# A change to a kernel

A Trainium2 kernel in Tile. Each change is traced through the code before it is run; then its result is given, and at the end why.

## The inputs

From the reference program:

~~~python
D_MODEL = 1024
BATCH = 1
SEQ = 1024
DEPTH = 2
N_MEM = 256
D_MAIN = D_MODEL
N_POOL_GROUPS = 4
POOL_WINDOWS = (2, 4, 8, 16)
POOL_GROUP = D_MAIN // N_POOL_GROUPS
FOX_HEADS = 16
FOX_HEAD_DIM = D_MAIN // FOX_HEADS
MEM_HEADS = 4
MEM_HEAD_DIM = 128
D_MEM = MEM_HEADS * MEM_HEAD_DIM
D_MIX = D_MAIN + D_MEM
D_IN = 2 * D_MIX
N_A = DEPTH // 2
N_B = DEPTH - N_A
Q_BLOCK = 128
ALPHA = (2 * DEPTH) ** 0.25
BETA = (8 * DEPTH) ** -0.25
LN_EPS = 1e-5
DEPTH_2 = 1
MIX_WIDTH = D_MODEL
GMLP_WIDTH = MIX_WIDTH // 2
RWKV_WIDTH = MIX_WIDTH - GMLP_WIDTH
HEAD_DIM = 64
GMLP_HEADS = GMLP_WIDTH // HEAD_DIM
RWKV_HEADS = RWKV_WIDTH // HEAD_DIM
CHUNK = 128
DECAY_LORA = 32
ICLR_LORA = 32
GATE_LORA = 96
RWKV_PROJ = 3 * RWKV_WIDTH + DECAY_LORA + ICLR_LORA + GATE_LORA
IN_WIDTH = 2 * GMLP_WIDTH + RWKV_PROJ
N_GROUPS = 4
EXPERTS_PER_GROUP = 8
N_EXPERTS = N_GROUPS * EXPERTS_PER_GROUP
TOP_K = 2
EXPERT_HIDDEN = 512
MOE_BLOCK = 128
RMS_EPS = 1e-6
GN_EPS = 64e-5
def setup_inputs(seed=0):
    out = dict(first_inputs(seed))
    for name, value in second_inputs(seed + 1).items():
        if name != "x":
            out[name + "_2"] = value
    return out
def setup_inputs(seed=0):
    import zlib
    import numpy as np
    out = dict(_drawn_inputs(seed))
    spreads = {}
    factors = {'mem': 2.888,
     'w_mem_kv': 2.747,
     'pool_scale': 3.359,
     'ada_b_2': 4.137,
     'norm1_g_2': 3.245,
     'gmlp_ln_w_2': 8.0,
     'gmlp_ln_b_2': 8.0,
     'gmlp_bs_2': 3.234,
     'rwkv_w2_2': 8.0,
     'rwkv_k_k_2': 21.809,
     'rwkv_k_a_2': 4.827,
     'rwkv_gn_w_2': 8.0,
     'rwkv_gn_b_2': 39.903,
     'norm2_g_2': 3.248,
     'router_group_b_2': 8.0,
     'router_expert_b_2': 25.15}
    for name, (base, spread) in spreads.items():
        noise = np.random.default_rng([zlib.crc32(name.encode()), seed]).standard_normal(out[name].shape)
        drawn = base * np.exp(spread * noise) if base else spread * noise
        out[name] = __import__('jax').numpy.asarray(drawn.astype(out[name].dtype))
    for name, factor in factors.items():
        out[name] = (out[name] * factor).astype(out[name].dtype)
    return out
~~~

## The kernel

This version passes the check below. Parts that the changes do not touch are left out, as marked.

~~~python
from contextlib import ExitStack
import numpy as np
import concourse.bass as bass
import concourse.tile as tile
from concourse import mybir
F32 = mybir.dt.float32
F32R = mybir.dt.float32r
BF16 = mybir.dt.bfloat16
I32 = mybir.dt.int32
AF = mybir.ActivationFunctionType
ALU = mybir.AluOpType
AX = mybir.AxisListType
PSUM = bass.MemoryType.PSUM
DRAM = bass.MemoryType.DRAM
S = 1024
D = 1024
NT = S // 128
KD = D // 128
ALPHA = 4.0 ** 0.25
# ... lines 20 to 23 left out
FOX_H = 16
# ... lines 25 to 27 left out
class Prog:
# ... lines 29 to 33 left out
        self.items = []
# ... lines 35 to 39 left out
    def pool(self, name, bufs=1, space=None, right=False):
        st = ExitStack()
        kw = {"reuse_waits": "tile", "side": "right" if right else "left"} if space is None else {"space": space}
# ... lines 43 to 45 left out
    def store(self, dst, src):
        self.later.append((self.item + self.lag, dst, src))
    def flush(self, upto=None):
        while self.later and (upto is None or self.later[0][0] <= upto):
            _, dst, src = self.later.pop(0)
            self.nc.sync.dma_start(dst, src)
# ... lines 52 to 55 left out
    def add(self, fn, *specs):
        self.items.append((fn, specs))
    def fence(self, n=0):
        self.items.append((None, n))
    def emit(self):
        specs, fences = [], []
        for fn, ss in self.items:
            if fn is None:
                fences.append(len(specs))
# ... lines 65 to 67 left out
        fences.append(n)
# ... lines 69 to 78 left out
        def split_one():
# ... lines 80 to 82 left out
            ap, cols, eng, *scale = specs[split]
            r = raws.pop(split)[:, :cols]
            if scale:
                row = scale[0]()
                rv = r.rearrange("p (k n) -> p k n", n=512)
                self.nc.gpsimd.tensor_tensor(rv, rv, row.unsqueeze(1).to_broadcast([128, cols // 512, 512]), ALU.mult)
            h = self.hl.tile([128, 1024], F32R, name="wh", tag="wh")[:, :cols]
            l = self.hl.tile([128, 1024], F32R, name="wl", tag="wl")[:, :cols]
            p = ap.shape[0]
            self.nc.scalar.copy(h[:p], r[:p])
# ... lines 93 to 96 left out
        for fn, ss in self.items:
# ... lines 98 to 117 left out
        self.items = []
    def mm3(self, ps, ah, al, bh, bl, start, stop):
        mm = self.nc.tensor.matmul
        mm(ps, ah, bh, start=start, stop=False)
        mm(ps, ah, bl, start=False, stop=False)
        mm(ps, al, bh, start=False, stop=stop)
    def split(self, h, l, src, eng="v"):
        self.nc.scalar.copy(h, src)
        e = self.nc.gpsimd if eng == "g" else self.nc.vector
        e.tensor_tensor(l, src, h.bitcast(F32), ALU.subtract)
    def bank(self):
        return self.ps1.tile([128, 512], F32, name="mm", tag="mm")
    def banks2(self):
        return self.ps2.tile([128, 1024], F32, name="at", tag="at")
    def weave(self, dense, side, per=1):
        k = 0
        for d, (fn, specs) in enumerate(dense):
            self.add(fn, *specs)
            c = 0
            while k < len(side) and side[k][0] <= d and c < per:
                self.add(side[k][1])
                k += 1
                c += 1
        for s in side[k:]:
            self.add(s[1])
    def setup(self):
# ... lines 144 to 153 left out
        self.small = self.pool("small", 4)
# ... lines 155 to 157 left out
        self.ident = c.tile([128, 128], F32, name="ident")
# ... lines 159 to 161 left out
        nc.gpsimd.affine_select(self.ident, ones, pattern=[[1, 128]], base=0, channel_multiplier=-1,
# ... lines 163 to 165 left out
        self.dram = self.pool("dram", 1, DRAM)
        self.x1d = self.dram.tile([S, D], F32, name="x1d")
        self.x2d = self.dram.tile([S, D], F32, name="x2d")
# ... lines 169 to 173 left out
    def load_xt(self, src, j):
        if j < KD:
            h, q = divmod(j, 4)
            t = self.ld.tile([128, 1024], F32, name="ld", tag="ld", bufs=6)
            self.lds[j] = tv = t.rearrange("p (k n) -> p k n", k=2)
            self.nc.sync.dma_start(tv, src[:, 2 * q:2 * q + 2, h * 512:(h + 1) * 512])
    def split_xt(self, j):
        h, q = divmod(j, 4)
        self.split(self.xh[h][:, 2 * q:2 * q + 2], self.xl[h][:, 2 * q:2 * q + 2], self.lds.pop(j))
    def proj(self, spec, evac, M=128):
        hold = {}
        def half(h):
            wh, wl = hold["w"]
            ps = self.bank()[:M]
            for k in range(KD):
                self.mm3(ps, wh[:, k], wl[:, k], self.xh[h][:, k], self.xl[h][:, k], k == 0, k == KD - 1)
            evac(h, ps)
        def first(w):
            hold["w"] = [t.rearrange("p (k n) -> p k n", k=KD) for t in w]
            half(0)
        return [(first, [spec]), (lambda: half(1), [])]
    def mem_kv(self, first, between):
        nc = self.nc
        self.kvd = self.dram.tile([128, 4, 1024], F32, name="kvd")
# ... lines 198 to 210 left out
        def mk(l, h, wt):
            wh, wl = [t.rearrange("p (k n) -> p k n", k=KD) for t in wt]
            ps = self.bank()[:, :NM]
            for k in range(KD):
                self.mm3(ps, wh[:, k], wl[:, k], self.memh[:, k], self.meml[:, k], k == 0, k == KD - 1)
            s = slice(h * NM, (h + 1) * NM)
            self.split(w[l][:, 0, s], w[l][:, 1, s], ps)
        hold = {}
        def mv(l, c, wt):
            wh, wl = [t.rearrange("p (k n) -> p k n", k=2) for t in wt]
            if c == 0:
                hold["ps"] = [self.bank() for _ in range(2)]
            for m in range(2):
                for j in range(2):
                    k = 2 * c + j
                    s = slice(m * 128, (m + 1) * 128)
                    self.mm3(hold["ps"][m], self.memh[:, k, s], self.meml[:, k, s], wh[:, j], wl[:, j],
                             k == 0, k == KD - 1)
            if c == 3:
                for m in range(2):
                    s = slice(m * 512, (m + 1) * 512)
                    self.split(w[l][:, 2, s], w[l][:, 3, s], hold["ps"][m])
# ... lines 233 to 236 left out
        for l in range(2):
            for c in range(8):
# ... lines 239 to 242 left out
                if n == 0:
                    self.add(first)
# ... lines 245 to 254 left out
    def mem_attention(self, l):
        nc = self.nc
        scale = 128.0 ** -0.5
        q, sg, P, PT = {}, {}, {}, {}
# ... lines 259 to 269 left out
        def logits(u):
# ... lines 271 to 273 left out
            for t in range(4):
                s = slice(t * 128, (t + 1) * 128)
                self.mm3(ps[:, t], qh[:, s], ql[:, s], self.mkh[:, hd], self.mkl[:, hd], True, True)
            st = self.small.tile([128, 16], F32, name="mst", tag="mst")
            nc.vector.reduce_max(st[:, 0:4], ps, axis=AX.X)
            nc.vector.tensor_scalar(st[:, 4:8], st[:, 0:4], -scale, None, ALU.mult)
            p = self.mp.tile([128, 4, NM], F32, name="P", tag="P", bufs=2)
            for t in range(4):
                nc.scalar.activation(p[:, t], ps[:, t], AF.Exp, bias=st[:, 4 + t:5 + t], scale=scale,
                                     accum_out=st[:, 8 + t:9 + t])
            nc.vector.reciprocal(st[:, 12:16], st[:, 8:12])
            for t in range(4):
                nc.vector.tensor_scalar(p[:, t], p[:, t], st[:, 12 + t:13 + t], None, ALU.mult)
            P[u] = p
        def turn(u):
            p = P.pop(u)
            ps = self.banks2().rearrange("p (m s) -> p m s", m=2)
            for m in range(2):
                for t in range(4):
                    nc.tensor.transpose(ps[:, m, t * 128:(t + 1) * 128], p[:, t, m * 128:(m + 1) * 128], self.ident)
# ... lines 294 to 296 left out
            PT[u] = (th, tl)
        def values(u):
            hd, h = u
            th, tl = PT.pop(u)
            ps = self.bank()
            for m in range(2):
                s = slice(hd * 128, (hd + 1) * 128)
                self.mm3(ps, self.mvh[:, m, s], self.mvl[:, m, s], th[:, m], tl[:, m], m == 0, m == 1)
            if h == 0:
                if hd == 0:
                    self.ymem = []
                self.ymem.append(self.y_tile())
            self.y_out(self.mp, self.ymem[hd], h, ps, 0.5, sg.pop(u))
        dense = []
        for hd in range(MEM_H):
            dense += self.proj((self.i["w_in"][l, 8 + hd], 1024, "g"), q_evac(hd))
            dense += self.proj((self.i["w_in"][l, 20 + hd], 1024, "g"), g_evac(hd))
        units = [(hd, h) for hd in range(MEM_H) for h in range(2)]
        side = []
        for n in range(len(units) + 2):
            fs = []
            if n < len(units):
                fs.append(lambda u=units[n]: logits(u))
            if 0 <= n - 1 < len(units):
                fs.append(lambda u=units[n - 1]: turn(u))
            if 0 <= n - 2 < len(units):
                fs.append(lambda u=units[n - 2]: values(u))
            hd, h = units[min(n, len(units) - 1)]
            side.append((4 * hd + 2 * h + 1, lambda fs=fs: [f() for f in fs]))
        dense[1:3] = dense[2:0:-1]
        return dense, side
    def silu2(self, pool, ps, bufs):
        nc = self.nc
        sg = pool.tile([128, 512], F32, name="sg", tag="sg", bufs=bufs)
        nc.scalar.activation(sg, ps, AF.Tanh, scale=0.5)
        nc.vector.scalar_tensor_tensor(sg, sg, 1.0, ps, op0=ALU.add, op1=ALU.mult)
        return sg
    def y_tile(self):
        return (self.yp.tile([128, 1024], F32R, name="yh", tag="yh"),
                self.yp.tile([128, 1024], F32R, name="yl", tag="yl"))
    def y_out(self, pool, y, h, ps, scale, sg):
        t = pool.tile([128, 512], F32, name="y32", tag="y32", bufs=1)
        self.nc.vector.scalar_tensor_tensor(t, ps, scale, sg, op0=ALU.mult, op1=ALU.mult)
        c = slice(h * 512, (h + 1) * 512)
        self.split(y[0][:, c], y[1][:, c], t, "g")
    def out_group(self, wname, l, g, ys, first, last=None, row=None):
        nc = self.nc
        hold = {}
        def quantum(i, half):
            ps = self.bank()
            for k in range(4):
                wh, wl = hold[half][k // 2]
                yh, yl = ys()[k]
                s = slice(i * 128, (i + 1) * 128)
                self.mm3(ps, yh[:, s], yl[:, s], wh[:, k % 2], wl[:, k % 2], k == 0, k == 3)
            r = self.r[i][:, half * 512:(half + 1) * 512]
            if first:
                nc.vector.scalar_tensor_tensor(r, r, ALPHA, ps, op0=ALU.mult, op1=ALU.add)
            else:
                nc.vector.tensor_tensor(r, ps, r, ALU.add)
            if last is not None and half == 1:
                last(i)
        def start(i, half, w0, w1):
            hold[half] = [[t.rearrange("p (k n) -> p k n", k=2) for t in w] for w in (w0, w1)]
            quantum(i, half)
        def item(i, half):
            if i:
                return (lambda: quantum(i, half), [])
            ap = self.i[wname][l, g, half] if l is not None else self.i[wname][g, half]
            ex = [] if row is None else [lambda: row()[:, half * 512:(half + 1) * 512]]
            return (lambda w0, w1: start(i, half, w0, w1), [(ap[0], 1024, "g", *ex), (ap[1], 1024, "g", *ex)])
        if last is None:
            return [item(i, half) for half in range(2) for i in range(NT)]
# ... lines 370 to 375 stand in the diff
        todo += [(n - 0.5, 0, it[0], it[1]) for n, it in enumerate(items)]
        todo += [(len(items) + 1.2 + 2 * n, 0, it[0], it[1]) for n, it in enumerate(more)]
        for n, _, f, specs in sorted(todo, key=lambda t: t[:2]):
            if n == len(items) - 2.5:
                self.add(f, *specs)
                self.fence(2)
            else:
                self.add(f, *specs)
    def cumsum(self, out, x, keep, tot):
        V = self.nc.vector
        runs = lambda t: t.rearrange("p (a b) -> p a b", b=32)
        V.memset(keep, 1.0)
        V.memset(runs(keep)[:, :, 0:1], 0.0)
        V.tensor_tensor_scan(out, keep, x, 0.0, op0=ALU.mult, op1=ALU.add)
        V.memset(tot, 0.0)
        V.tensor_tensor_scan(tot[:, 1:], runs(keep)[:, :, 1], runs(out)[:, :, 31], 0.0, op0=ALU.mult, op1=ALU.add)
        V.tensor_tensor(runs(out), runs(out), tot[:, :32].unsqueeze(2).to_broadcast([tot.shape[0], 32, 32]), ALU.add)
    def row(self, pool, src, name):
        t = pool.tile([128, src.shape[-1]], F32, name=name)
        self.nc.sync.dma_start(t, bass.AP(tensor=src.tensor, offset=src.offset, ap=[[0, 128], [1, src.shape[-1]]]))
# ... lines 396 to 398 left out
    def layer_norm(self, i):
        nc = self.nc
        r = self.r[i]
        st = self.small.tile([128, 18], F32, name="lst", tag="lst")
# ... lines 403 to 410 left out
    def norm_unit(self, i):
        r, st = self.r[i], self.lst[i]
        self.nc.scalar.activation(r, r, AF.Identity, bias=st[:, 17:18], scale=st[:, 15:16])
# ... lines 414 to 417 left out
    def turn_rows(self, i, src):
        nc = self.nc
        h, o = divmod(i, 4)
        s = slice(o * 128, (o + 1) * 128)
        ps = self.banks2().rearrange("p (k t) -> p k t", k=KD)
        for k in range(KD):
            nc.tensor.transpose(ps[:, k], src[:, k * 128:(k + 1) * 128], self.ident)
        self.split(self.xh[h][:, :, s], self.xl[h][:, :, s], ps)
    def layer0(self):
# ... lines 427 to 460 left out
        ymem = lambda: self.ymem
        U, PM, SG = {}, {}, {}
        self.ymain = {}
        def u_evac(g, j):
            w = W[g]
            def f(h, ps):
# ... lines 467 to 472 left out
                nc.scalar.copy(u[:, 16:], ps)
# ... lines 474 to 496 left out
        def mix(g, w):
            wh, wl = [t.rearrange("p (k n) -> p k n", k=2) for t in w]
            for j in range(2):
                self.ymain[2 * g + j] = self.y_tile()
            for h in range(2):
                for j in range(2):
                    y = self.ymain[2 * g + j]
                    ph, pl = PM[g, h]
                    ps = self.bank()
                    s = slice(j * 128, (j + 1) * 128)
                    for k in range(2):
                        self.mm3(ps, wh[:, k, s], wl[:, k, s], ph[:, k], pl[:, k], k == 0, k == 1)
                    c = 2 * g + j
                    self.y_out(self.pg, y, h, ps, self.psc[:, c:c + 1], SG.pop((g, j, h)))
        def ug(g):
            it = []
            for j in range(2):
                it += self.proj((self.i["w_in"][0, 2 * g + j], 1024, "g"), u_evac(g, j))
            for j in range(2):
                it += self.proj((self.i["w_in"][0, 12 + 2 * g + j], 1024, "g"), g_evac(g, j))
            return it
# ... lines 518 to 520 left out
        L = u[0] + self.out_group("w_out", 0, 0, ymem, True) + [mixitem(0)] + u[1] + [mixitem(1)] + u[2][:2]
        L += self.out_group("w_out", 0, 1, lambda: [self.ymain[k] for k in range(4)], False)
        L += u[2][2:] + [mixitem(2)] + u[3] + [mixitem(3)]
        for it in L:
            self.add(it[0], *it[1])
# ... lines 526 to 533 left out
        d, self.side = self.mem_attention(1)
        self.first, self.rest = d[:2], d[2:]
        def scale(i):
            self.norm_scale(i)
            self.store(self.x1d[i * 128:(i + 1) * 128], self.r[i])
        og = self.out_group("w_out", 0, 2, lambda: [self.ymain[k] for k in range(4, 8)], False, self.layer_norm)
        self.out_rows(og, [(1, self.norm_unit), (2, scale), (5, lambda i: self.turn_rows(i, self.r[i]))], self.first)
        self.add(lambda: self.close("ln", "r"))
    def layer1_proj(self):
        nc = self.nc
        dt = self.dram.tile
        self.qd = dt([8, 2, 128, S], F32, name="qd")
        self.kd = dt([8, 2, 128, S], F32, name="kd")
        self.vd = dt([NT, 128, FOX_H, 128], F32, name="vd")
        self.gd = dt([8, 128, S], F32, name="gd")
        self.ncd = dt([FOX_H, S], F32, name="ncd")
# ... lines 550 to 554 left out
        self.weave(self.rest, [(k - 2, f) for k, f in self.side])
# ... lines 556 to 559 left out
        hold = {}
        def qk_evac(dst, p, scale):
            def f(h, ps):
                if h == 0:
                    hold["t"] = [self.st.tile([128, S], F32R, name=f"qk{a}", tag=f"qk{a}", bufs=2) for a in "hl"]
                th, tl = hold["t"]
                c = slice(h * 512, (h + 1) * 512)
                nc.scalar.activation(th[:, c], ps, AF.Copy, scale=scale)
                nc.vector.scalar_tensor_tensor(tl[:, c], ps, scale, th[:, c].bitcast(F32), op0=ALU.mult, op1=ALU.subtract)
# ... lines 569 to 577 left out
        def f_evac(h, ps):
            st = self.st
            if h == 0:
                self.fb = st.tile([16, 1], F32, name="fb")
                nc.sync.dma_start(self.fb, self.i["b_forget"])
                hold["f"] = st.tile([16, S], F32, name="fe")
                hold["c"] = [st.tile([16, S], F32, name=f"c{a}") for a in range(2)]
            nc.scalar.activation(hold["c"][0][:, h * 512:h * 512 + 512], ps, AF.Identity, bias=self.fb)
        def f_tail():
            x, m, e = hold["c"] + [hold["f"]]
            nc.vector.tensor_scalar(m, x, 0.0, None, ALU.min)
            nc.vector.scalar_tensor_tensor(e, m, 2.0, x, op0=ALU.mult, op1=ALU.subtract)
            nc.scalar.activation(e, e, AF.Exp)
            nc.scalar.activation(e, e, AF.Ln, bias=1.0)
        def f_scan():
            x, m, e = hold["c"] + [hold["f"]]
# ... lines 594 to 597 left out
        def v_group(g):
            hold = {}
            def quantum(i):
                h, o = divmod(i, 4)
                s = slice(o * 128, (o + 1) * 128)
                ps = self.bank()[:, :256]
                for k in range(KD):
                    wh, wl = hold["w"][k // 4]
                    self.mm3(ps, self.xh[h][:, k, s], self.xl[h][:, k, s], wh[:, k % 4], wl[:, k % 4],
                             k == 0, k == KD - 1)
                v = self.st.tile([128, 4, 2, 64], F32R, name="vst", tag="vst", bufs=3)
                self.split(v[:, :, 0], v[:, :, 1], ps.rearrange("p (a b) -> p a b", a=4))
                self.store(self.vd[i][:, 4 * g:4 * g + 4], v.rearrange("p a b c -> p a (b c)").bitcast(F32))
            def start(w0, w1):
                hold["w"] = [[t.rearrange("p (k n) -> p k n", k=4) for t in w] for w in (w0, w1)]
                quantum(0)
            it = [(start, [(self.i["w_v"][g, c], 1024, "g") for c in range(2)])]
            return it + [(lambda i=i: quantum(i), []) for i in range(1, NT)]
        dense = self.proj((self.i["w_f"], KD * 16, "g"), f_evac, M=16)
        for p in range(8):
            dense += self.proj((self.i["w_in"][1, p], 1024, "g"), qk_evac(self.qd, p, -0.125))
        for p in range(8):
            dense += self.proj((self.i["w_k"][p], 1024, "g"), qk_evac(self.kd, p, 1.0))
        for g in range(4):
            dense += v_group(g)
        for p in range(8):
            dense += self.proj((self.i["w_in"][1, 12 + p], 1024, "g"), g_evac(p))
        ad = {}
        def mod_load(m):
            if m < 48:
                n, j = divmod(m, 4)
                ad[m] = t = self.st.tile([128, 2, 512], F32, name="ad", tag="ad", bufs=3)
                nc.sync.dma_start(t, self.i["ada_w"][n, j].rearrange("p (k n) -> p k n", k=2))
        def mod_unit(n, j):
# ... lines 632 to 640 left out
            n, j = divmod(m, 4)
            t = ad.pop(m)
            if j == 0:
                hold["mb", n] = b = st.tile([1, 512], F32, name="mb", tag="mb", bufs=3)
                nc.sync.dma_start(b, self.i["ada_b"][:, n * 512:(n + 1) * 512])
            for a in range(2):
                k = 2 * j + a
                s = self.cc[:, k:k + 1]
                if k == 0:
                    hold["acc"] = st.tile([128, 512], F32, name="acc", tag="acc", bufs=2)
                    nc.vector.tensor_scalar(hold["acc"], t[:, a], s, None, ALU.mult)
                else:
                    nc.vector.scalar_tensor_tensor(hold["acc"], t[:, a], s, hold["acc"], op0=ALU.mult, op1=ALU.add)
            mod_load(m + 3)
            if j == 3:
                hold["accs"] = hold.get("accs", []) + [(n, hold["acc"])]
        def mod_sum():
            n, acc = hold["accs"].pop(0)
            ps = self.bank()[:1]
            nc.tensor.matmul(ps, self.ones[:, 0:1], acc, start=True, stop=True)
            b = hold["mb", n]
            nc.vector.tensor_tensor(b, ps, b, ALU.add)
            self.store(self.modd[:, n * 512:(n + 1) * 512], b)
        side = [(2, f_tail), (5, f_scan)]
        for m in range(49):
            side.append((4 + m, lambda m=m: mod_unit(*divmod(m, 4))))
            if m and m % 4 == 0:
                side.append((6 + m, mod_sum))
        side.sort(key=lambda t: t[0])
        self.weave(dense, side, 2)
        self.add(lambda: self.close("st", "xt"))
# ... lines 672 to 678 stand in the diff
            self.r = [rp.tile([128, D], F32, name=f"r{i}") for i in range(NT)]
            self.fx = self.pool("fx")
            ib = self.fx.tile([128, 128], BF16, name="identb")
            nc.vector.tensor_copy(ib, self.ident)
            mb = self.fx.tile([128, 128], BF16, name="maskb")
            zero = self.fx.tile([128, 128], BF16, name="zerob")
            nc.vector.memset(zero, 0.0)
            nc.gpsimd.affine_select(mb, zero, pattern=[[-1, 128]], base=0, channel_multiplier=1,
                                    compare_op=ALU.is_ge, fill=MASKED)
            self.identb, self.maskb = ib, mb
        def load_r():
            for i in range(NT):
                nc.sync.dma_start(self.r[i], self.x1d[i * 128:(i + 1) * 128])
        def load_head(hd):
            p, e = divmod(hd, 2)
            s = slice(64 * e, 64 * e + 64)
            fx = self.fx
            A[hd] = a = fx.tile([128, S], F32R, name="qa", tag="qa", bufs=2)
            B[hd] = b = fx.tile([128, S], F32R, name="kb", tag="kb", bufs=2)
            C[hd] = c = fx.tile([64, S], F32R, name="kc", tag="kc", bufs=2)
            V[hd] = v = fx.tile([128, NT, 128], F32R, name="vv", tag="vv", bufs=2)
            nc.sync.dma_start(a[0:64].bitcast(F32), self.qd[p, 0, s])
            nc.sync.dma_start(a[64:128].bitcast(F32), self.qd[p, 1, s])
            nc.sync.dma_start(b[0:64].bitcast(F32), self.kd[p, 0, s])
            nc.sync.dma_start(b[64:128].bitcast(F32), self.kd[p, 0, s])
            nc.sync.dma_start(c.bitcast(F32), self.kd[p, 1, s])
            nc.sync.dma_start(v.bitcast(F32), self.vd[:, :, hd].rearrange("i p c -> p i c"))
            NCB[hd] = n = fx.tile([128, S], F32, name="ncb", tag="ncb", bufs=2)
# ... lines 707 to 713 stand in the diff
            ps = self.banks2()
            n = (i + 1) * 128
            qs = slice(i * 128, n)
            a, b, c = A[hd], B[hd], C[hd]
            for n0 in range(0, n, 512):
                n1 = min(n, n0 + 512)
                nc.tensor.matmul(ps[:, n0:n1], a[:, qs], b[:, n0:n1], start=True, stop=False)
                if n1 == n:
                    nc.tensor.matmul(ps[:, n - 128:n], self.identb, self.maskb, start=False, stop=False,
                                     skip_group_check=True)
                nc.tensor.matmul(ps[:, n0:n1], a[0:64, qs], c[:, n0:n1], start=False, stop=True)
            L[u] = ps
        def soft(u):
# ... lines 727 to 747 stand in the diff
            if i % 2 == 0:
                t = {}
                for a in "hl":
                    t[a, 0] = self.fx.tile([128, 4, 256], F32R, name=f"pt{a}0", tag=f"pt{a}0", bufs=2)
                    if i >= 4:
                        t[a, 1] = self.fx.tile([128, 4, 256], F32R, name=f"pt{a}1", tag=f"pt{a}1", bufs=1)
                PT[hd, i // 2] = t
            t = PT[hd, i // 2]
            c = slice((i % 2) * 128, (i % 2) * 128 + 128)
            T[u] = []
            for q in range(2):
                k0, k1 = 4 * q, min(4 * q + 4, i + 1)
                if k1 > k0:
                    T[u].append((t["h", q][:, :k1 - k0, c], t["l", q][:, :k1 - k0, c], ps[:, k0:k1]))
            for h, l, src in T[u]:
                nc.scalar.copy(h, src)
        def turn_l(u):
            for h, l, src in T.pop(u):
                nc.vector.tensor_tensor(l, src, h.bitcast(F32), ALU.subtract)
        def values(hd, b):
            p, e = divmod(hd, 2)
            t = PT.pop((hd, b))
            ps = self.bank()[:, :256]
# ... lines 771 to 777 left out
            if b == 0 and e == 0:
                O[p] = self.fx.tile([128, S], F32, name="oo", tag="oo", bufs=2)
            x = self.fx.tile([64, 256], F32, name="ox", tag="ox", bufs=2)
            X[hd, b] = (ps, x)
        def values_x(hd, b):
            ps, x = X[hd, b]
            nc.scalar.copy(x, ps[64:128])
        def values_o(hd, b):
            p, e = divmod(hd, 2)
            ps, x = X.pop((hd, b))
            nc.vector.tensor_tensor(O[p][64 * e:64 * e + 64, b * 256:b * 256 + 256], ps[0:64], x, ALU.add)
            if b == 3 and e == 1:
                y = self.ymain[p] = self.y_tile()
                o, g = O.pop(p), G.pop(p)
                nc.vector.scalar_tensor_tensor(o, o, 0.5, g, op0=ALU.mult, op1=ALU.mult)
                self.split(y[0], y[1], o, "g")
        self.add(begin)
        self.add(lambda: load_head(0))
        self.add(load_r)
        units = [(hd, i) for hd in range(FOX_H) for i in range(NT)]
        side = []
# ... lines 799 to 815 stand in the diff
            if pv:
                values(pv[0], pv[1] // 2)
            if old:
# ... lines 819 to 832 stand in the diff
                self.add(it[0], *it[1])
        def end_fox():
            self.close("fx")
            self.ln = ln = self.pool("ln", right=True)
            self.gt = self.row(ln, self.i["ln_g"][1], "gt")
            self.bt = self.row(ln, self.i["ln_b"][1], "bt")
            self.g1 = self.row(ln, self.i["norm1_g"], "g1")
            sc = self.row(ln, self.modd[:, D:2 * D], "sc")
            self.b1 = self.row(ln, self.modd[:, 0:D], "b1")
            nc.vector.scalar_tensor_tensor(self.g1, sc, 1.0, self.g1, op0=ALU.add, op1=ALU.mult)
            self.open_xt()
        self.add(end_fox)
        Hn, S2 = {}, {}
        def scale(i):
            self.norm_scale(i)
            self.store(self.x2d[i * 128:(i + 1) * 128], self.r[i])
            Hn[i] = h = self.ln.tile([128, D], F32, name="hn", tag="hn", bufs=3)
            S2[i] = self.rms(h, self.r[i])
        def modulate(i):
            h = Hn[i]
            nc.vector.scalar_tensor_tensor(h, self.r[i], S2[i], self.g1, op0=ALU.mult, op1=ALU.mult)
            nc.gpsimd.tensor_tensor(h, h, self.b1, ALU.add)
        og = self.out_group("w_out", 1, 2, lambda: [self.ymain[k] for k in range(4, 8)], False, self.layer_norm)
        self.out_rows(og, [(1, self.norm_unit), (2, scale), (4, modulate), (6, lambda i: self.turn_rows(i, Hn[i]))])
        self.add(lambda: self.close("ln", "r", "y"))
    def rms(self, tmp, x):
        nc = self.nc
        st = self.small.tile([128, 4], F32, name="rst", tag="rst")
        nc.scalar.activation(tmp, x, AF.Square, accum_out=st[:, 0:1])
# ... lines 862 to 864 left out
    def proj_rows(self, spec, evac):
        hold = {}
        def quantum(i):
            h, o = divmod(i, 4)
            s = slice(o * 128, (o + 1) * 128)
            ps = self.bank()[:, :256]
            for k in range(KD):
                wh, wl = hold["w"][k // 4]
                self.mm3(ps, self.xh[h][:, k, s], self.xl[h][:, k, s], wh[:, k % 4], wl[:, k % 4],
                         k == 0, k == KD - 1)
            evac(i, ps)
        def start(w0, w1):
            hold["w"] = [[t.rearrange("p (k n) -> p k n", k=4) for t in w] for w in (w0, w1)]
            quantum(0)
        it = [(start, [(spec[c], 1024, "g") for c in range(2)])]
        return it + [(lambda i=i: quantum(i), []) for i in range(1, NT)]
    def col(self, pool, name, n=4):
        src = self.i[name]
        t = pool.tile([src.shape[0], src.shape[1]], F32, name=name)
        self.nc.sync.dma_start(t, src)
        return t
    def rwkv_front(self):
        nc = self.nc
        V, G, A = nc.vector, nc.gpsimd, nc.scalar
        dt = self.dram.tile
        sp = {n: dt([8, 128, 4, 128], F32, name=n + "d") for n in ("at", "bt", "kt", "rt", "vt")}
        sp.update({n: dt([4, 128, S], F32, name=n + "d") for n in ("bon", "gate", "E", "k")})
# ... lines 892 to 894 left out
        Z, O = {}, {}
        w = {}
        def begin():
# ... lines 898 to 908 left out
            for e in range(2):
                q = slice(64 * e, 64 * e + 64)
                G.affine_select(lo[q], self.ones[q, 0:64], pattern=[[1, 64]], base=0, channel_multiplier=-1,
                                compare_op=ALU.is_gt, fill=0.0)
                G.affine_select(inc[q], self.ones[q, 0:64], pattern=[[1, 64]], base=0, channel_multiplier=-1,
# ... lines 914 to 929 left out
            G.memset(w["keep"], 1.0)
            G.memset(w["keep"][:, :, 0:1], 0.0)
            w["z1"] = [rw.tile([64, S], F32R, name="z1" + a) for a in "hl"]
            ca = rw.tile([128, 14], F32, name="ca")
            w["ca"] = [ca[:, k:k + 1] for k in range(14)]
        def shift(h, ps, dst, mu, omu, ca):
            c = slice(h * 512, (h + 1) * 512)
            A.activation(dst[:, c], ps, AF.Identity, scale=omu)
# ... lines 938 to 943 left out
        def t4(n, bufs=1):
            return self.rw.tile([128, S], F32, name=n, tag=n, bufs=bufs)
# ... lines 946 to 964 left out
        def l2_evac(h, ps):
            if h == 0:
                w["t2"] = t4("z", 3)
                w["z2"] = [self.rw.tile([96, S], F32R, name="z2" + a, tag=n) for a, n in (("h", "kk"), ("l", "keep"))]
            shift(h, ps, w["t2"][:96], w["mu2"], w["omu2"], w["ca"][13][:96])
            if h == 1:
                t = w["t2"][:96]
                A.activation(t, t, AF.Tanh, scale=0.5)
                V.tensor_scalar(t, t, 0.5, 0.5, ALU.mult, ALU.add)
                self.split(w["z2"][0], w["z2"][1], t)
        def lora(wt, zt, rows, p):
            ps = self.banks2()
            m = slice(p * 128, (p + 1) * 128)
            for h in range(2):
                c = slice(h * 512, (h + 1) * 512)
                self.mm3(ps[:, c], wt[0][rows, m], wt[1][rows, m], zt[0][rows, c], zt[1][rows, c], True, True)
# ... lines 981 to 988 left out
        def blocks(src):
            ps = self.banks2()
            for h in range(2):
                c = slice(h * 512, (h + 1) * 512)
                nc.tensor.matmul(ps[:, c], self.one, src[:, c], start=True, stop=True)
            return ps
        def s_decay(p):
            if p == 0:
                w["E"] = self.iv.tile([128, 2, S], F32, name="E2", tag="LT")
            t = t4("T", 3)
            A.activation(t, lora(w["wa"], w["z1"], slice(0, 32), p), AF.Tanh, bias=w["w0"][:, p:p + 1], scale=0.5)
            a = O["A", p] = self.iv.tile([128, S], F32, name="A", tag="prod", bufs=2)
            A.activation(a, lora(w["wa"], w["z1"], slice(32, 64), p), AF.Tanh, bias=w["a0"][:, p:p + 1], scale=0.5)
# ... lines 1002 to 1005 left out
        def s_square(p):
            sq = O["sq", p] = t4("T", 3)
            A.activation(sq, Z["k", p], AF.Square, scale=w["k_k"][:, p:p + 1])
        def s_norm(p):
            n = O["n", p] = t4("T", 3)
            V.tensor_scalar(n, blocks(O.pop(("sq", p))), 1e-24, None, ALU.max)
        def s_exp(p):
            e = w["E"][:, p % 2]
            ei = O["Ei", p] = t4("Ei", 2)
            A.activation(ei, e, AF.Exp, scale=-1.0)
            A.activation(e, e, AF.Exp)
            n = O["n", p]
            A.activation(n, n, AF.Ln)
            A.activation(n, n, AF.Exp, scale=-0.5)
            V.tensor_copy(self.wC[:, p], chan(e)[:, :, 63])
            out("E", p, e)
        def s_keys(p):
            k, a, e, ei = Z.pop(("k", p)), O.pop(("A", p)), chan(w["E"][:, p % 2]), O.pop(("Ei", p))
            kk = t4("kk")
            V.scalar_tensor_tensor(kk, k, w["k_k"][:, p:p + 1], O.pop(("n", p)), op0=ALU.mult, op1=ALU.mult)
            f = t4("T", 3)
            V.tensor_scalar(f, a, w["k_a"][:, p:p + 1], w["ok_a"][:, p:p + 1], ALU.mult, ALU.add)
            G.tensor_tensor(k, k, f, ALU.mult)
            out("k", p, k)
            at = O["at"] = ot()
            V.scalar_tensor_tensor(chan(at)[:, :, 1:], chan(kk)[:, :, 1:], -1.0, e[:, :, :63], op0=ALU.mult, op1=ALU.mult)
            V.tensor_scalar(chan(at)[:, :, 0:1], chan(kk)[:, :, 0:1], -1.0, None, ALU.mult)
            bt = O["bt"] = ot()
# ... lines 1034 to 1036 left out
            G.tensor_tensor(kt, k, ei, ALU.mult)
# ... lines 1038 to 1040 left out
        def s_gram(p):
            at, bt = O["at"], O["bt"]
# ... lines 1043 to 1048 left out
            V.tensor_tensor(chan(l), ps, self.mlo[:, None, :].to_broadcast([128, 16, 64]), ALU.mult)
            for e in range(2):
                nc.sync.dma_start(self.Ld[p, e].rearrange("c s t -> s c t"), chan(l)[64 * e:64 * e + 64])
        def s_gate(p):
            o = ot()
            A.copy(o, lora(w["g2"], w["z2"], slice(0, 96), p))
            out("gate", p, o)
        def s_load(p):
            O["e"], O["k"] = t4("Ei", 2), t4("Ei", 2)
            nc.sync.dma_start(O["e"], sp["E"][p])
            nc.sync.dma_start(O["k"], sp["k"][p])
        def s_read(p):
            r = Z["r", p]
            pr = O["pr"] = t4("T", 3)
            V.scalar_tensor_tensor(pr, r, w["r_k"][:, p:p + 1], O["k"], op0=ALU.mult, op1=ALU.mult)
            V.tensor_tensor(r, r, O["e"], ALU.mult)
            out("rt", p, r)
        def s_bonus(p):
# ... lines 1067 to 1069 left out
            V.tensor_tensor(o, blocks(O["pr"]), v, ALU.mult)
            out("bon", p, o)
        self.add(begin)
        dense = self.proj((self.i["w_l1"], KD * 64, "g"), l1_evac, M=64)
        zd = lambda n, p: self.proj((self.i["w_z"][4 * "rkv".index(n) + p], 1024, "g"), z_evac(n, p))
        for p in range(4):
            dense += zd("k", p)
        for p in range(4):
            dense += zd("v", p) + zd("r", p)
            if p == 0:
                dense += self.proj((self.i["w_l2"], KD * 96, "g"), l2_evac, M=96)
        side = []
        for p in range(4):
            d = 2 + 2 * p
            for k, f in ((0, s_decay), (1, s_square), (2, s_norm), (2, s_exp), (3, s_keys), (4, s_gram)):
                side.append((d + k, lambda f=f, p=p: f(p)))
            d = 10 + 4 * p + 2 * (p > 0)
            for k, f in ((0 if p else 2, s_load), (3, s_read), (5 if p < 3 else 3, s_bonus)):
                side.append((d + k, lambda f=f, p=p: f(p)))
            side.append((17 + 3 * p, lambda p=p: s_gate(p)))
        return dense, side
    def rwkv_inverse(self):
        nc = self.nc
        V = nc.vector
        dt = self.dram.tile
# ... lines 1095 to 1097 left out
        def begin():
            iv = self.iv
            w["L"] = iv.tile([128, 2, 32, 32], F32, name="LT", tag="LT")
            w["T"] = iv.tile([128, 2, 32, 32], F32, name="TT")
            for b in range(2):
                s = slice(32 * b, 32 * b + 32)
                nc.sync.dma_start(w["L"][:, b], self.Ld[:, :, :, s, s].rearrange("p e c s t -> (p e c) s t"))
# ... lines 1105 to 1107 left out
        def step(t, b):
            T, L = w["T"][:, b], w["L"][:, b]
            pr = self.iv.tile([128, 1024], F32, name="prod", tag="prod", bufs=2)[:, :t * t]
            pr = pr.rearrange("p (c s) -> p c s", c=t)
            lcol = bass.AP(tensor=L.tensor, offset=L.offset + t, ap=[L.ap[0], [0, t], [32, t]])
            V.tensor_tensor(pr, T[:, :t, :t], lcol, ALU.mult)
            V.tensor_reduce(T[:, :t, t], pr, axis=AX.X, op=ALU.add)
        def end():
# ... lines 1116 to 1122 left out
            V.tensor_copy(w["L"][:, 0].rearrange("p t c -> p t c"), w["T"][:, 0].rearrange("p c t -> p t c"))
            nc.sync.dma_start(self.Tnd.rearrange("p e c s t -> (p e c) s t"), w["L"][:, 0])
        return [begin] + [lambda t=t, b=b: step(t, b) for t in range(1, 32) for b in range(2)] + [end]
    def gmlp_proj(self):
# ... lines 1127 to 1137 left out
        it = []
        for n in "vu":
            for g in range(2):
                it += self.proj_rows(self.i["w_z" + n][g], evac(n, g))
        return begin, it
    def gmlp_mix(self):
        nc = self.nc
        w = {}
        def begin():
            self.ya = [self.xt.tile([128, 4, S], F32R, name="ya" + a, tag=f"xh{k}") for k, a in enumerate("hl")]
            w["v"] = [self.xt.tile([128, NT, 512], F32R, name="gv" + a, tag=f"xl{k}") for k, a in enumerate("hl")]
        def cut(i):
            self.split(w["v"][0][:, i], w["v"][1][:, i], self.gv[:, i], "vg"[i % 2])
        def setup():
# ... lines 1152 to 1154 left out
            ws = g.tile([128, 8, 128], F32, name="ws")
            nc.sync.dma_start(ws, self.i["ws"])
            nc.gpsimd.affine_select(ws, ws, pattern=[[0, 8], [1, 128]], base=0, channel_multiplier=-1,
# ... lines 1158 to 1161 left out
        def norm(i):
            v = self.gv[:, i]
            st = self.small.tile([128, 12], F32, name="gst", tag="gst")
            nc.vector.bn_stats(st[:, 0:6], v)
            nc.vector.bn_aggr(st[:, 6:8], st[:, 0:6])
            nc.vector.tensor_scalar(st[:, 8:9], st[:, 7:8], LN_EPS, None, ALU.add)
            self.rsqrt(st[:, 9:10], st[:, 8:9], None)
            nc.vector.scalar_tensor_tensor(v, v, st[:, 6:7], w["lw"], op0=ALU.subtract, op1=ALU.mult)
            nc.vector.scalar_tensor_tensor(v, v, st[:, 9:10], w["lb"], op0=ALU.mult, op1=ALU.add)
# ... lines 1171 to 1186 left out
    def rwkv_merge(self):
        nc = self.nc
        PE = nc.tensor
# ... lines 1190 to 1195 left out
        def tile(n):
            return self.mg.tile([128, 16, 32], F32, name=n, tag=n, bufs=2)
# ... lines 1198 to 1213 left out
        def first(p):
# ... lines 1215 to 1230 left out
    def rwkv_chain(self):
        nc = self.nc
        V, G, PE, A = nc.vector, nc.gpsimd, nc.tensor, nc.scalar
# ... lines 1234 to 1247 left out
        def load(g):
# ... lines 1249 to 1259 left out
            for o in range(2):
                c = 2 * g + o
                M = w["M", c] = cw.tile([128, 8, 2, 64], F32, name="M4", tag="M4", bufs=4)
                for e in range(2):
                    nc.sync.dma_start(M[HI, e::2, 0], sp["at"][g, 64 * e:64 * e + 64, :, 64 * o:64 * o + 64])
                T = w["T", c] = cw.tile([64, 8, 64], F32, name="T2", tag="T2", bufs=4)
# ... lines 1266 to 1305 left out
            t = w["X"] = self.cw.tile([64, 8, 64], F32, name="X", tag="X", bufs=1)
# ... lines 1307 to 1311 left out
        def c2(c):
            ps = self.bank()[HI].rearrange("t (h v) -> t h v", h=8)
            T, X, vu = w.pop(("T", c)), w["X"], w["VU", c]
# ... lines 1315 to 1352 left out
    def rwkv_out(self):
        nc = self.nc
        V, G = nc.vector, nc.gpsimd
# ... lines 1356 to 1389 left out
    def block2(self):
        nc = self.nc
        dense, side = self.rwkv_front()
# ... lines 1393 to 1398 left out
        A = self.add
        nf = len(dense)
        dense = dense + gp
# ... lines 1402 to 1427 left out
        side = [x for _, x in sorted(enumerate(side), key=lambda t: (t[1][0], t[0]))]
# ... lines 1429 to 1453 left out
    def block2_out(self):
        nc = self.nc
        V, G, PE = nc.vector, nc.gpsimd, nc.tensor
# ... lines 1457 to 1475 left out
        def scale(i):
# ... lines 1477 to 1497 left out
        for it in self.out_group("w_out2", None, 0, ya, False, row=gate):
            self.add(it[0], *it[1])
        for _ in range(self.raw2_bufs):
# ... lines 1501 to 1529 left out
        h = pool.tile([128, 1024], F32R, name="wh", tag="wh")
        l = pool.tile([128, 1024], F32R, name="wl", tag="wl")
# ... lines 1532 to 1534 left out
    def route(self):
        nc = self.nc
        V, G, PE, A = nc.vector, nc.gpsimd, nc.tensor, nc.scalar
# ... lines 1538 to 1544 left out
        G.iota(iota, pattern=[[1, 128]], base=0, channel_multiplier=0, allow_small_or_imprecise_dtypes=True)
# ... lines 1546 to 1554 left out
        def T(shape, name, dt=F32):
# ... lines 1556 to 1559 left out
        G.affine_select(up, one, pattern=[[1, 128]], base=0, channel_multiplier=-1, compare_op=ALU.is_gt, fill=0.0)
# ... lines 1561 to 1563 left out
        G.iota(tok, pattern=[[S, 2], [128, NT]], base=1, channel_multiplier=1, allow_small_or_imprecise_dtypes=True)
# ... lines 1565 to 1589 left out
        O = []
# ... lines 1591 to 1673 left out
    def extra_slots(self):
        V, PE = self.nc.vector, self.nc.tensor
# ... lines 1676 to 1699 left out
        ps = self.banks2().rearrange("p (k t) -> p k t", k=KD)
# ... lines 1701 to 1713 left out
        self.nc.scalar.activation(sg, ps, AF.Tanh, scale=0.5)
        self.nc.vector.scalar_tensor_tensor(sg, sg, 1.0, ps, op0=ALU.add, op1=ALU.mult)
        return sg
    def a_up(self, sg, ps):
        self.nc.vector.scalar_tensor_tensor(sg, sg, 0.5, ps, op0=ALU.mult, op1=ALU.mult)
    def a_turn(self, a):
        ps = self.bank().rearrange("p (k t) -> p k t", k=4)
# ... lines 1721 to 1732 left out
        self.nc.vector.scalar_tensor_tensor(y, ps, wt, self.g2row, op0=ALU.mult, op1=ALU.mult)
        return y
    def experts(self):
        nc = self.nc
        X, PG, PU, PD, SG, AT, Y = {}, {}, {}, {}, {}, {}, {}
# ... lines 1738 to 1742 left out
        for _ in range(self.hl_bufs):
            self.moe_split()
        X[0] = self.x_turn(self.xg[0])
# ... lines 1746 to 1785 left out
    def overflow(self):
        nc = self.nc
        V, PE = nc.vector, nc.tensor
# ... lines 1789 to 1822 left out
    def final(self):
        nc = self.nc
        V, G = nc.vector, nc.gpsimd
# ... lines 1826 to 1828 left out
        ys = [[f.tile([128, D], F32, name=f"fy{k}{i}") for k in range(2)] for i in range(NT)]
# ... lines 1830 to 1832 left out
        st = f.tile([128, NT, 4], F32, name="fst")
# ... lines 1834 to 1855 left out
def chunks(w, n):
    K, N = w.shape
    return np.ascontiguousarray(w.reshape(K // 128, 128, N // n, n).transpose(2, 1, 0, 3)).reshape(N // n, 128, -1)
def rows512(w, per):
    K, N = w.shape
# ... lines 1861 to 1941 left out
~~~

## The check

Each version is built for the chip and then run in the instruction-level simulator with its race detector on. The run must end, and the outputs must be finite and agree with the reference within bounds. A version can fail by a data race, a semaphore race, a deadlock, NaN or inf, wrong values, a read of memory that it has not written, or a refusal by the build. The simulator fills memory that was never written with NaN and refuses most reads of bytes that still belong to an earlier tile. Tile gives a tile its slot at its first write; tiles of one tag take their slots in the order in which the code first writes them, while other ready work may be reordered; a deadlock over slots is found when the kernel is built.

## Change 1, to the kernel above

~~~diff
--- before.py
+++ after.py
@@ -370,6 +370,26 @@
         order = [(i + j, half) for i in (0, 6) for half in range(2) for j in range(2)]
         order[4:4] = [(i, half) for i in range(2, 6) for half in range(2)]
         return [item(i, half) for i, half in order]
+    def out_pair(self, wname, l, g, c, ys, first):
+        nc = self.nc
+        hold = {}
+        def quantum(i, half):
+            ps = self.bank()
+            wh, wl = hold[half]
+            s = slice(i * 128, (i + 1) * 128)
+            for k, (yh, yl) in enumerate(ys()):
+                self.mm3(ps, yh[:, s], yl[:, s], wh[:, k], wl[:, k], k == 0, k == 1)
+            r = self.r[i][:, half * 512:(half + 1) * 512]
+            if first:
+                nc.vector.scalar_tensor_tensor(r, r, ALPHA, ps, op0=ALU.mult, op1=ALU.add)
+            else:
+                nc.vector.tensor_tensor(r, ps, r, ALU.add)
+        def start(*ws):
+            for half, w in enumerate(ws):
+                hold[half] = [t.rearrange("p (k n) -> p k n", k=2) for t in w]
+            quantum(0, 0)
+        items = [(start, [(self.i[wname][l, g, half][c], 1024, "g") for half in range(2)])]
+        return items + [(lambda i=i, half=half: quantum(i, half), []) for i in range(NT) for half in range(2)][1:]
     def out_rows(self, items, fs, more=()):
         done = [2, 3] + [2 * i + 1 for i in range(2, 6)] + [14, 15]
         todo = [(done[i] + lag, i, lambda i=i, f=f: f(i), ()) for lag, f in fs for i in range(NT)]
@@ -672,7 +692,8 @@
     def layer1_fox(self):
         nc = self.nc
         A, B, C, V, NCB, G = {}, {}, {}, {}, {}, {}
-        P, PT, O, L, T, X = {}, {}, {}, {}, {}, {}
+        P, PT, O, L, T, X, SUM = {}, {}, {}, {}, {}, {}, {}
+        rsd = self.dram.tile([FOX_H, 8, 128], F32, name="rsd")
         self.ymain = {}
         def begin():
             rp = self.pool("r", right=True)
@@ -707,7 +728,7 @@
             src = self.ncd[hd:hd + 1]
             nc.sync.dma_start(n, bass.AP(tensor=src.tensor, offset=src.offset, ap=[[0, 128], [1, S]]))
             if e == 0:
-                G[p] = g = fx.tile([128, S], F32, name="gg", tag="gg", bufs=1)
+                G[p] = g = fx.tile([128, S], F32, name="gg", tag="gg", bufs=2)
                 nc.sync.dma_start(g, self.gd[p])
         def qk(u):
             hd, i = u
@@ -727,21 +748,33 @@
             hd, i = u
             n = (i + 1) * 128
             ps = L.pop(u)
-            st = self.small.tile([128, 4], F32, name="fst", tag="fst")
-            p = self.fx.tile([128, S], F32, name="pp", tag="pp", bufs=4)
+            if i == 0:
+                SUM[hd] = self.small.tile([128, 16], F32, name="fst", tag="fst")
+            st = SUM[hd]
+            p = P[u] = self.fx.tile([128, S], F32, name="pp", tag="pp", bufs=3)
             nc.vector.tensor_tensor_reduce(out=p[:, :n], in0=ps[:, :n], in1=NCB[hd][:, :n], scale=1.0, scalar=3e38,
-                                           op0=ALU.add, op1=ALU.min, accum_out=st[:, 0:1])
-            nc.scalar.activation(p[:, :n], p[:, :n], AF.Exp, bias=st[:, 0:1], scale=-1.0, accum_out=st[:, 2:3])
-            P[u] = p, st
-        def norm(u):
-            hd, i = u
-            n = (i + 1) * 128
-            p, st = P[u]
-            nc.vector.reciprocal(st[:, 3:4], st[:, 2:3])
-            nc.gpsimd.tensor_tensor(p[:, :n], p[:, :n], st[:, 3:4].to_broadcast([128, n]), ALU.mult)
+                                           op0=ALU.add, op1=ALU.min, accum_out=st[:, i:i + 1])
+            nc.scalar.activation(p[:, :n], p[:, :n], AF.Exp, bias=st[:, i:i + 1], scale=-1.0,
+                                 accum_out=st[:, 8 + i:9 + i])
+        def sums(hd):
+            st = SUM.pop(hd)
+            p, e = divmod(hd, 2)
+            nc.vector.reciprocal(st[:, 0:8], st[:, 8:16])
+            ps = self.bank()[0:8, 0:128]
+            nc.tensor.transpose(ps, st[:, 0:8], self.ident)
+            t = self.small.tile([8, 128], F32, name="rs8", tag="rs8", bufs=2)
+            nc.scalar.copy(t, ps)
+            nc.sync.dma_start(rsd[hd], t)
+            if e == 0:
+                G["s", p] = self.fx.tile([128, S], F32, name="rs", tag="rs")
+            src = rsd[hd]
+            nc.sync.dma_start(G["s", p][64 * e:64 * e + 64],
+                              bass.AP(tensor=src.tensor, offset=src.offset, ap=[[0, 64], [1, S]]))
+            if e == 1:
+                nc.gpsimd.tensor_tensor(G[p], G[p], G.pop(("s", p)), ALU.mult)
         def turn(u):
             hd, i = u
-            p, _ = P.pop(u)
+            p = P.pop(u)
             ps = self.banks2().rearrange("p (k t) -> p k t", t=128)
             for k in range(i + 1):
                 nc.tensor.transpose(ps[:, k], p[:, k * 128:(k + 1) * 128], self.ident)
@@ -799,17 +832,15 @@
         N = len(units)
         def step(n):
             u = lambda k: units[n - k] if 0 <= n - k < N else None
-            new, old = u(0), u(3)
-            pv = u(4) if u(4) and u(4)[1] % 2 else None
-            px = u(5) if u(5) and u(5)[1] % 2 else None
+            new, old = u(0), u(2)
+            pv = u(3) if u(3) and u(3)[1] % 2 else None
+            px = u(4) if u(4) and u(4)[1] % 2 else None
             if new and new[1] == 0 and new[0] + 1 < FOX_H:
                 load_head(new[0] + 1)
             if old:
                 turn(old)
             if px:
                 values_x(px[0], px[1] // 2)
-            if u(1):
-                norm(u(1))
             if new:
                 qk(new)
                 soft(new)
@@ -819,14 +850,15 @@
                 turn_l(old)
             if px:
                 values_o(px[0], px[1] // 2)
-        side = [lambda n=n: step(n) for n in range(N + 5)]
-        mem = self.out_group("w_out", 1, 0, lambda: self.ymem, True)
-        g0 = self.out_group("w_out", 1, 1, lambda: [self.ymain[k] for k in range(4)], False)
+            if old and old[1] == 7:
+                sums(old[0])
+        side = [lambda n=n: step(n) for n in range(N + 4)]
         dense = {}
-        for j, it in enumerate(mem):
-            dense.setdefault(4 + j, []).append(it)
-        for j, it in enumerate(g0):
-            dense.setdefault(68 + j, []).append(it)
+        plan = [(0, 0, 4, 1), (0, 1, 20, 2), (1, 0, 52, 1), (1, 1, 68, 2)]
+        for g, c, n0, by in plan:
+            ys = lambda g=g, c=c: [(self.ymain if g else self.ymem)[2 * c + k] for k in range(2)]
+            for j, it in enumerate(self.out_pair("w_out", 1, g, c, ys, g + c == 0)):
+                dense.setdefault(n0 + by * j, []).append(it)
         for n, f in enumerate(side):
             self.add(f)
             for it in dense.get(n, []):
~~~

### Trace

1. Hunks in order.
 - `out_pair`: new; takes PSUM tag `mm`, weight tags `wh`/`wl`, `self.r`.
 - `layer1_fox` head: dict `SUM`, DRAM tile `rsd` [16, 8, 128].
 - `load_head`: `gg` goes from one slot to two.
 - `soft`/`norm`: `fst` widens to [128, 16], one tile per head; `pp` goes from 4 to 3 slots; `norm` goes away; `sums` is new (tags `rs8`, `rs`, one `mm` bank, two DMAs).
 - `turn`: `P.pop(u)` now gives one tile.
 - `step`: lags 3, 4, 5 become 2, 3, 4.
 - Tail: `sums` call, `N + 4` steps, four `out_pair` groups in `plan`.

2. Algebra of the deferred division. `norm` multiplied each row of `p` by 1/sum. Now `p` stays exp(min − x), at most 1 with at least one 1 per row, so each sum lies in [1, 1024]. The value product is linear in `p`, and query is the free index of `O[p]`. The factor for a query must therefore reach its column on the 64 partitions of the head.
 - `st[:, 8 + i]` at partition q is the sum of query 128·i + q.
 - The transpose of `st[:, 0:8]` gives `ps[i, q]`, and `rsd[hd]` in flat order is query 0..1023.
 - The read `[[0, 64], [1, S]]` spreads it over partitions 64e..64e+63, the same rows that `O[p][64 * e:64 * e + 64, ...]` uses.
 - `G[p]` times that, then `o * 0.5 * g`, carries the factor once. The algebra holds.

3. Is every column of `SUM[hd]` written before `sums`? For head 0, `soft` runs at steps 0..7 and fills columns 0..7 and 8..15. `sums(0)` comes when `old == (0, 7)`, at n = 9. The reciprocal overwrites columns 0..7, the exp biases, whose last reader is the exp of step 7; Tile tracks that write-after-read. Head 1 takes its own `fst` tile at step 8, so two are live, and `small` has 4 slots. For head 15, `sums` runs at n = 129, within `range(N + 4)` = 0..131.

4. Is the factor in `G[p]` before its use? For p = 0, `sums(0)` runs at 9, `sums(1)` at 17 with the gpsimd multiply, and `values_o(1, 3)` at n = 15 + 4 = 19 pops `G[0]`. For p = 7 these are 121, 129 and 131, the last step. The multiply reads and writes SBUF only, so GpSimd is legal. `rs` gets both halves, from e = 0 and e = 1, before the multiply reads 128 partitions. Its single slot is rewritten at step 25, after the reader at 17.
 - `gg`: `G[1]` loads at step 8 while `G[0]` is needed until 19, hence two slots; `G[2]` loads at 24. That closes.

5. Is the DRAM round trip ordered? `nc.sync.dma_start(rsd[hd], t)` is followed by a read of the same bytes on the same queue. The Trainium skill's DMA page says two DMAs on one queue are not ordered and that the completion semaphore is needed. `rsd` is a Tile DRAM tile and the hand-built AP keeps `src.tensor` and `src.offset`, so its range, hd·1024 to hd·1024 + 1023, sits on the tracked tensor; Tile generates the wait. The AP has the form that `ncd` and `row` use for tiles written by stores.

6. The transpose operands: `in` is [128, 8] fp32 in SBUF, identity is [128, 128] fp32, output is [8, 128] fp32 from partition 0, 512 bytes of one bank. ScalarE copies it to `t`, [8, 128]. TensorE writes PSUM and ScalarE may read it. Shapes and memories agree.

7. Could the extra `mm` bank stall? At n = 9, `pv` is u(3) = (0, 6), even, so no `values`; `px` is (0, 5) and its bank's last reader, `values_o`, comes before `sums`. The new bank waits only for the reciprocal of already computed sums and frees after one ScalarE copy. Dense banks are taken and evacuated in one item. No cycle.

8. `pp` with 3 slots: at step n, `turn(u(2))` is coded before `soft(new)`. Tiles n−2, n−1 and n make three even without early release, and tile n−3 was read at n−1. The `pt` tiles keep their relation: `turn` lag 2 with `values` lag 3, as 3 with 4. At the even step n = 8 (i = 6), `turn` writes `pth1` of b = 3 ahead of `values` of b = 2 in code. That copy depends on nothing `values` lacks, and `values` needs only finished `pt` tiles, so the slot comes free.

9. `out_pair` by hand. `start` gets two specs, half 0 and half 1 of chunk c; each splits to [128, 2, 512]. `quantum(0, 0)` runs, then the list without its first entry: (0,1), (1,0) ... (7,1), 16 items. Flags are start at k = 0 and stop at k = 1, six matmuls into one 512-column bank. In `out_group`, chunk c held k = 2c and 2c + 1; `ys` gives exactly `[2 * c + k]`. `first` is true only for g + c = 0, so ALPHA is applied once to every block, by the earliest group. The lambdas bind g and c.

10. Are the inputs there? Plan spans: 4..19, 20..50, 52..67, 68..98, with no overlap, so spec order equals start order, and two weight pairs are held, as before. (1,0) needs `ymain[0]` (step 19) and `ymain[1]` (35); it starts at 52. (1,1) needs `ymain[2]` (51) and `ymain[3]` (67); it starts at 68. Both are met.

11. Y slots. The count of `yp` is left out. Taking four as the tightest case: `ymain[0]` is written at step 19, coded before the dense item of step 19 that last reads `ymem[0]`. Is that a cycle? That item needs its weights, a bank and `r`, none of which depends on `ymain[0]`, so its reads complete and release the slot. Next: `ymain[1]` at 35 against a release at 19; `ymain[2]` and `[3]` at 51 and 67 against 50; `ymain[4]` and `[5]` at 83 and 99 against 67; `[6]` and `[7]` at 115 and 131 against 98. Four suffice.

12. Held weights now live up to 31 steps instead of 8. A prefetched split that needed one of their slots would wait that long for it. The emission lines are left out. Such a waiting copy and the readers it awaits share no data.

13. Space: `gg` +4 KiB, `rs` +4 KiB, `pp` −4 KiB, so `fx` grows by 4 KiB; `small` grows by about 1.2 KiB (`rs8` 2 × 512 B, `fst` a little). The pool totals of this phase cannot be formed, since slot counts of `hl`, the raw tiles and `yp` are not printed. This remains the open risk.

14. Weighing. Nothing printed gives a race, wrong values or an unwritten read. The riskiest new access is the broadcast read of `rsd[hd]` straight after its write, closed by `tensor=src.tensor, offset=src.offset` on a tracked tile. A refusal for space comes next, then a slot cycle through the longer-held weights. The forecast is a pass.

Verdict before the run: it passes the check (chance of passing: 80 in 100).

### Result

The version passed the check.

## Why change 1 passed

A near version deadlocked:

~~~text
DeadlockException: Deadlock detected!
Tile qa_8437 (needed by I-8441, InstDMACopy from kernel.py::701) is waiting for a slot of tag 'qa' (without tag= or offset=, a tile's tag is its name) of pool 'fx' (bufs=2); all of that tag's slots are held by qa_7931, qa_8182.
Tile yh_8321 (needed by I-8324, InstTensorCopy from kernel.py::125) is waiting for a slot of tag 'yh' (without tag= or offset=, a tile's tag is its name) of pool 'y' (bufs=4); all of that tag's slots are held by yh_4227, yh_4455, yh_4683, yh_4821.
If the tiles on a line above must be live at the same time, raise bufs= for their tag or give some of them another tag.
  line 1951, in kernel: with tile.TileContext(nc) as tc:
~~~

From that version to this one:

~~~diff
--- before.py
+++ after.py
@@ -371,4 +371,24 @@
         order[4:4] = [(i, half) for i in range(2, 6) for half in range(2)]
         return [item(i, half) for i, half in order]
+    def out_pair(self, wname, l, g, c, ys, first):
+        nc = self.nc
+        hold = {}
+        def quantum(i, half):
+            ps = self.bank()
+            wh, wl = hold[half]
+            s = slice(i * 128, (i + 1) * 128)
+            for k, (yh, yl) in enumerate(ys()):
+                self.mm3(ps, yh[:, s], yl[:, s], wh[:, k], wl[:, k], k == 0, k == 1)
+            r = self.r[i][:, half * 512:(half + 1) * 512]
+            if first:
+                nc.vector.scalar_tensor_tensor(r, r, ALPHA, ps, op0=ALU.mult, op1=ALU.add)
+            else:
+                nc.vector.tensor_tensor(r, ps, r, ALU.add)
+        def start(*ws):
+            for half, w in enumerate(ws):
+                hold[half] = [t.rearrange("p (k n) -> p k n", k=2) for t in w]
+            quantum(0, 0)
+        items = [(start, [(self.i[wname][l, g, half][c], 1024, "g") for half in range(2)])]
+        return items + [(lambda i=i, half=half: quantum(i, half), []) for i in range(NT) for half in range(2)][1:]
     def out_rows(self, items, fs, more=()):
         done = [2, 3] + [2 * i + 1 for i in range(2, 6)] + [14, 15]
@@ -834,11 +854,10 @@
                 sums(old[0])
         side = [lambda n=n: step(n) for n in range(N + 4)]
-        mem = self.out_group("w_out", 1, 0, lambda: self.ymem, True)
-        g0 = self.out_group("w_out", 1, 1, lambda: [self.ymain[k] for k in range(4)], False)
         dense = {}
-        for j, it in enumerate(mem):
-            dense.setdefault(6 + 4 * j, []).append(it)
-        for j, it in enumerate(g0):
-            dense.setdefault(71 + 4 * j, []).append(it)
+        plan = [(0, 0, 4, 1), (0, 1, 20, 2), (1, 0, 52, 1), (1, 1, 68, 2)]
+        for g, c, n0, by in plan:
+            ys = lambda g=g, c=c: [(self.ymain if g else self.ymem)[2 * c + k] for k in range(2)]
+            for j, it in enumerate(self.out_pair("w_out", 1, g, c, ys, g + c == 0)):
+                dense.setdefault(n0 + by * j, []).append(it)
         for n, f in enumerate(side):
             self.add(f)
~~~

The tight place is the tag `yh`, which the message shows as `bufs=4`. On entering the fox layer the four `ymem` tiles hold every slot, and the first new tile is `ymain[0]`, written by `values_o(1, 3)` at step 19.

In the near version `out_group` reads `yh, yl = ys()[k]` for all four k in each of its 16 items, placed at `6 + 4 * j`, steps 6 to 66. No `ymem` slot can come free before the item of step 66, while a slot is wanted at step 19. The message says the same: `yh_8321`, needed by I-8324, waits while four far older tiles, likely `ymem`, hold the tag. The `qa` load likely stalls behind it, since its two holders are heads whose work cannot finish. The message does not print the whole cycle.

`plan` with `[2 * c + k]` prevents this. Items of (0, 0) at steps 4 to 19 are the only readers of `ymem[0]` and `ymem[1]`; (0, 1) ends at 50. New tiles come at 19, 35, 51 and 67, then at 83, 99, 115 and 131 after releases at 67 and 98. Only at step 19 does a write share its step with the last read of the tile whose slot it takes, and that last read does not depend on the new tile.

The rule, slots of a tag being limited by `bufs`, comes from the message.

On a chip. No chip run of this version is shown, and a pass in the simulator leaves that open.

The trace in hindsight. The forecast was right, and step 11 decided it: it set each `ymain` write against the last read of the tile whose slot it takes, and saw the one close case at step 19. Step 10 supplied the spans 4..19, 20..50, 52..67 and 68..98. 

Step 11 assumed four `yp` slots because the line is left out; the near version's message confirms `bufs=4`. Step 12 rested on unseen emission lines and step 13 on pool sizes that are not printed. The pass settles both: the longer-held weights make no cycle, and the space fits. The trace closed the real risk, but it did not show how little slack a slower spacing of whole-group items would have left.

To carry over. When accumulation items are spread over a longer pipeline, list for each operand tile the step of its last read and compare it with the step at which the next tile of the same tag is first written, given that tag's `bufs`.
